# A change to a kernel

A Trainium2 kernel in Tile for eight cores. Each change is traced through the code before it is run; then its result is given, and at the end why.

## The inputs

From the reference program:

~~~python
D_MODEL = 1024
BATCH = 1
SEQ = 256
DEPTH = 2
D_MIX = D_MODEL
HEAD_DIM = 64
RWKV_WIDTH = D_MIX // 2
RWKV_HEADS = RWKV_WIDTH // HEAD_DIM
MOBA_WIDTH = D_MIX - RWKV_WIDTH
MOBA_HEADS = MOBA_WIDTH // HEAD_DIM
DECAY_LORA = 64
ICLR_LORA = 64
GATE_LORA = 128
RWKV_PROJ = 3 * RWKV_WIDTH + DECAY_LORA + ICLR_LORA + GATE_LORA
MOBA_PROJ = 3 * MOBA_WIDTH
D_PROJ = RWKV_PROJ + MOBA_PROJ
LNX_EPS = 64e-5
MOBA_BLOCK = 256
MOBA_TOPK = 3
MOBA_Q_CHUNK = 16
REL_BUCKETS = 32
REL_MAX_DISTANCE = 1024
MEM_LEN = 256
XATTN_HEADS = 4
XATTN_HEAD_DIM = D_MODEL // XATTN_HEADS
D_FF = ((8 * D_MODEL // 3 + 127) // 128) * 128
FFN_RES_WEIGHT = 0.5
NORM_EPS = 1e-6
kernel_name = "hybrid_rwkv7_moba_macaron"
_drawn_inputs = setup_float32
def setup_float32(seed: int = 0) -> dict:
    key = jax.random.key(0)
    ks = iter(jax.random.split(key, 40))
    f32 = jnp.float32
    def nrm(shape, scale):
        return scale * jax.random.normal(next(ks), shape, f32)
    def dense(fan_in, fan_out):
        return nrm((DEPTH, fan_in, fan_out), fan_in ** -0.5)
    def gain(n):
        return 1.0 + nrm((DEPTH, n), 0.02)
    W = RWKV_WIDTH
    return {
        "x": nrm((BATCH, SEQ, D_MODEL), 1.0),
        "mem": nrm((BATCH, MEM_LEN, D_MODEL), 1.0),
        "rel_bias": nrm((MOBA_HEADS, REL_BUCKETS), 0.5),
        "final_norm_g": 1.0 + nrm((D_MODEL,), 0.02),
        "ffn1_norm_g": gain(D_MODEL),
        "ffn1_w_in": dense(D_MODEL, 2 * D_FF),
        "ffn1_w_out": dense(D_FF, D_MODEL),
        "mix_norm_g": gain(D_MODEL),
        "w_mix_in": dense(D_MODEL, D_PROJ),
        "w_mix_out": dense(D_MIX, D_MODEL),
        "rwkv_mu": jax.random.uniform(next(ks), (DEPTH, RWKV_PROJ), f32),
        "rwkv_w0": jnp.linspace(-6.0, -1.0, W, dtype=f32)[None, :] + nrm((DEPTH, W), 0.1),
        "rwkv_w_up": nrm((DEPTH, DECAY_LORA, W), 0.5 * DECAY_LORA ** -0.5),
        "rwkv_a0": nrm((DEPTH, W), 0.1),
        "rwkv_a_up": dense(ICLR_LORA, W),
        "rwkv_g_up": dense(GATE_LORA, W),
        "rwkv_k_k": 0.85 + nrm((DEPTH, W), 0.02),
        "rwkv_k_a": 1.0 + nrm((DEPTH, W), 0.02),
        "rwkv_r_k": nrm((DEPTH, RWKV_HEADS, HEAD_DIM), 0.1),
        "rwkv_ln_g": gain(W),
        "rwkv_ln_b": nrm((DEPTH, W), 0.02),
        "xattn_norm_g": gain(D_MODEL),
        "mem_norm_g": gain(D_MODEL),
        "xattn_w_q": dense(D_MODEL, D_MODEL),
        "xattn_w_kv": dense(D_MODEL, 2 * D_MODEL),
        "xattn_w_o": dense(D_MODEL, D_MODEL),
        "ffn2_norm_g": gain(D_MODEL),
        "ffn2_w_in": dense(D_MODEL, 2 * D_FF),
        "ffn2_w_out": dense(D_FF, D_MODEL),
    }
def setup_float32(seed=0):
    import zlib
    import numpy as np
    out = dict(_drawn_inputs(seed))
    spreads = {}
    factors = {'final_norm_g': 3.007,
     'ffn1_norm_g': 4.018,
     'rwkv_w_up': 2.992,
     'rwkv_a0': 2.693,
     'rwkv_k_k': 8.0,
     'rwkv_k_a': 4.998,
     'rwkv_ln_g': 5.605,
     'rwkv_ln_b': 5.243,
     'xattn_norm_g': 8.0,
     'mem_norm_g': 8.0,
     'ffn2_norm_g': 5.361}
    for name, (base, spread) in spreads.items():
        noise = np.random.default_rng([zlib.crc32(name.encode()), seed]).standard_normal(out[name].shape)
        drawn = base * np.exp(spread * noise) if base else spread * noise
        out[name] = jnp.asarray(drawn.astype(out[name].dtype))
    for name, factor in factors.items():
        out[name] = (out[name] * factor).astype(out[name].dtype)
    return out
def setup_inputs():
    return {k: jnp.asarray(v).astype(jnp.bfloat16) for k, v in setup_float32(0).items()}
~~~

## The kernel

This version passes the check below. Parts that the changes do not touch are left out, as marked.

~~~python
import math
import numpy as np
import concourse.bass as bass
from concourse import mybir
ACT = mybir.ActivationFunctionType
ALU = mybir.AluOpType
AX = mybir.AxisListType
BF = mybir.dt.bfloat16
F16 = mybir.dt.float16
F32 = mybir.dt.float32
I32 = mybir.dt.int32
F32R = mybir.dt.float32r
ALL8 = ("core_a", "core_b", "hbm")
HEAD = ("core_a", "core_b")
GROUPS = [list(range(8))]
FH = 352
DECAY = 0.5 * math.exp(-0.5)
LOG_SHIFT = 18
def input_shard_spec():
    return {
        "x": (None, ALL8, None),
        "mem": (None, "hbm", None),
# ... lines 23 to 55 left out
    oh = np.concatenate([e[:32], cm], 1).astype(np.float32)
# ... lines 57 to 65 left out
def kernel(tc, ins, outs):
    nc = tc.nc
    V, S, T, GP, SP = nc.vector, nc.scalar, nc.tensor, nc.gpsimd, nc.sync
    from contextlib import ExitStack
    with ExitStack() as stk:
        cp = stk.enter_context(tc.tile_pool(name="const", bufs=1))
        wp = stk.enter_context(tc.tile_pool(name="wts", bufs=1))
        ap = stk.enter_context(tc.tile_pool(name="act", bufs=1))
        rp = stk.enter_context(tc.tile_pool(name="rw", bufs=1))
        pp = stk.enter_context(tc.tile_pool(name="ps", bufs=1, space=bass.MemoryType.PSUM))
        dp = stk.enter_context(tc.tile_pool(name="dr", bufs=1, space=bass.MemoryType.DRAM))
        def ps(dt=F32, n=512):
            return pp.tile([128, n], dt, tag="ps", bufs=5, name="ps")
        def pf(dt=F32, n=512):
            return pp.tile([128, n], dt, tag="pf", bufs=2, name="pf")
        def order(a, b, sync=False):
            cls = mybir.DependencyClass.Sync if sync else mybir.DependencyClass.NoSync
            tc.add_manual_dep(a.ins, b.ins.name, mybir.DependencyInfo(cls, mybir.DependencyReason.DATA), reason="order")
            return a
        state = {"tab": None, "pl": None, "last": []}
        def table(name):
            if state["tab"] == name:
                return
            if name == "lnexp":
                i = S.preload_act_table_set("natural_log_exp_and_others")
            else:
                i = S.preload_act_table({"silu": ACT.Silu, "tanh": ACT.Tanh}[name])
            for a in state["last"]:
                order(i, a)
            state["tab"], state["pl"], state["last"] = name, i, []
        def tact(**kw):
            i = order(S.activation(**kw), state["pl"])
            state["last"].append(i)
            return i
        def exchange(dst, src, after=None, **pat):
            with tc.collective(replica_groups=GROUPS, shared_outs=[dst], sems=1) as cc:
                if after is not None:
                    for s in cc.barrier_signals[:1]:
                        tc.add_manual_dep(s, after.ins.name, mybir.DependencyInfo(mybir.DependencyClass.NoSync, mybir.DependencyReason.DATA), reason="order")
                (recv,) = cc.sems
                inc = cc.remote_dma_broadcast_einops(dst, src, remote_sem=recv, **pat)
                cc.wait_inc(recv, inc, acquire=[dst])
        class InOrder:
            on = False
            def __init__(self, eng):
                self.eng, self.last = eng, None
            def __getattr__(self, name):
                f = getattr(self.eng, name)
                def call(*a, **k):
                    i = f(*a, **k)
                    if InOrder.on:
                        if self.last is not None:
                            order(i, self.last)
                        self.last = i
                    else:
                        self.last = None
                    return i
                return call
        def exchange2(dsts, srcs, **pat):
            with tc.collective(replica_groups=GROUPS, shared_outs=list(dsts), sems=len(dsts)) as cc:
                incs = [cc.remote_dma_broadcast_einops(d, s, remote_sem=m, **pat) for d, s, m in zip(dsts, srcs, cc.sems)]
                for d, m, inc in zip(dsts, cc.sems, incs):
                    cc.wait_inc(m, inc, acquire=[d])
        PE = T
        V, S, T, GP = InOrder(V), InOrder(S), InOrder(T), InOrder(GP)
        cf_np, off, ci_np, oh_np = _consts()
        import ml_dtypes
        id_d = nc.inline_tensor(np.eye(128).astype(ml_dtypes.bfloat16), name="id")
        cf_d = nc.inline_tensor(cf_np, name="cf")
        ci_d = nc.inline_tensor(ci_np, name="ci")
        xs = ap.tile([32, 1024], BF, tag="zs", name="xs")
        SP.dma_start(out=xs[:], in_=ins["x"][0])
        identb = cp.tile([128, 128], BF, name="identb")
        nc.scalar.dma_start(out=identb[:], in_=id_d[:, :])
        mem_sb = cp.tile([128, 1024], BF, name="mem_sb")
        nc.scalar.dma_start(out=mem_sb[:], in_=ins["mem"][0])
        gain_rows = cp.tile([88, 128], BF, name="gain_rows")
        r = 0
        gbase = {}
        SP.dma_start(out=gain_rows[0:16, :], in_=ins["ffn1_norm_g"][:, :].flatten().rearrange("(r c) -> r c", c=128))
        for nm in ("ffn1", "mix", "xattn", "ffn2", "mem", "final"):
            gbase[nm] = r
            r += 8 if nm == "final" else 16
        cf = cp.tile([128, cf_np.shape[1]], F32, name="cf_sb")
        pid = SP.partition_id()
        table("lnexp")
        for nm in ("mem", "mix", "xattn", "ffn2", "final"):
            src = ins[nm + "_norm_g"]
            n = 8 if nm == "final" else 16
            a = src[:] if nm == "final" else src[:, :].flatten()
            nc.scalar.dma_start(out=gain_rows[gbase[nm] : gbase[nm] + n, :], in_=a.rearrange("(r c) -> r c", c=128))
        def C(k):
            return cf[:, off[k][0] : off[k][0] + off[k][1]]
        ident = cp.tile([128, 128], F32, name="ident")
        ones = cp.tile([64, 128], F32, name="ones")
        V.memset(ones[:], 1.0)
        ident16 = cp.tile([128, 128], F16, name="ident16")
        onesb = cp.tile([128, 512], BF, name="onesb")
        V.memset(onesb[:], 1.0)
        junk_ps = pp.tile([128, 512], F32, tag="pd", name="junk_ps")
        def warm(n, ref, N=512):
            with tc.high_priority(offset=-300):
                for i in range(n):
                    m = PE.matmul(junk_ps[:, 0:N], lhsT=onesb[:, 0:128], rhs=onesb[:, 0:N], start=True, stop=True)
                    order(m, ref, sync=ref.ins.engine != m.ins.engine)
                    ref = m
        def bias_const(val, nm):
            t = cp.tile([128, 1], F32, name=nm)
            V.memset(t[:], val)
            return t
# ... lines 176 to 179 left out
        DEPTH = 4.0
        def ld_after(ref, big=True, us=1.6, **kw):
            d = SP.dma_start(**kw)
            if ref is not None:
                order(d, ref, sync=True)
                if big and not state.get("free"):
                    j = len(queued)
                    left = DEPTH
                    while j > 0 and left > 0:
                        j -= 1
                        left -= queued[j][1]
                    if left <= 0:
                        order(d, queued[j][0], sync=True)
                    queued.append((d, us))
            for kw in smalls[: 3 if big else 0]:
                ld_after(ref, big=False, **kw)
            del smalls[: 3 if big else 0]
            return d
        def load_ffn(nm, l, pieces=1, tags=("win", "wout"), ref=None, split=False):
            win = wp.tile([128, 8, 2 * FH], BF, tag=tags[0], name="win")
            W = ins[nm + "_w_in"][l]
            step = 8 // pieces
            def piece(q, ref):
                ks = slice(q * step, (q + 1) * step)
                for h in range(2):
                    ld_after(
                        ref,
                        out=win[:, ks, h * FH : (h + 1) * FH],
                        in_=W[q * step * 128 : (q + 1) * step * 128, bass.ds(pid * FH + h * 2816, FH)].rearrange("(k p) n -> p k n", p=128),
                    )
            for q in range(1 if pieces > 1 else pieces):
                piece(q, ref)
            wout = wp.tile([128, 3, 1024], BF, tag=tags[1], name="wout")
            Wo = ins[nm + "_w_out"][l]
            def rest(ref):
                for q in range(1, pieces):
                    piece(q, ref)
                ld_after(ref, out=wout[:, 0:2, :], in_=Wo[0:256, :].rearrange("(k p) n -> p k n", p=128))
                ld_after(ref, out=wout[0:96, 2, :], in_=Wo[256:352, :])
            if not split:
                rest(ref)
                return win, wout
            return win, wout, rest
        def load_mix(l, ref=None, split=0):
            wm = wp.tile([128, 8, 640], BF, tag="wm", bufs=1, name="wm")
            W = ins["w_mix_in"][l]
            def ld(dst, src_off, n, dyn):
                idx = bass.ds(pid * 64 + src_off, n) if dyn else slice(src_off, src_off + n)
                ld_after(ref, us=0.73, out=wm[:, :, dst : dst + n], in_=W[:, idx].rearrange("(k p) n -> p k n", p=128))
            parts = [(128, 512, 64, True), (192, 1600, 64, False), (0, 0, 64, True), (64, 1536, 64, False), (256, 1664, 128, False),
                     (384, 1024, 64, True), (448, 1792, 64, True), (512, 2816, 64, True), (576, 2304, 64, True)]
            for a in parts[: split or 9]:
                ld(*a)
            def rest(r2):
                nonlocal ref
                ref = r2
                for a in parts[split:]:
                    ld(*a)
            return (wm, rest) if split else wm
        def load_mixout(l, ref=None, split=False):
            wo = wp.tile([128, 8, 1024], BF, tag="wmo", bufs=1, name="wmo")
            W = ins["w_mix_out"][l]
            def half(h, ref):
                ld_after(ref, out=wo[64 * h : 64 * h + 64, :, :], in_=W[512 * h : 512 * h + 512, :].rearrange("(r p) n -> p r n", p=64))
            half(0, ref)
            if split:
                return wo, lambda ref: half(1, ref)
            half(1, ref)
            return wo
        def load_xa(l, ref=None):
            xw = wp.tile([128, 16, 512], BF, tag="xaw", name="xaw")
            wq = xw[:, 0:4, :].rearrange("p a (b n) -> p (a b) n", n=256)
            wkv = xw[:, 4:12, :].rearrange("p (h a) (b n) -> p h (a b) n", h=2, n=256)
            wo = xw[:, 12:16, :].rearrange("p (h a) n -> p h (a n)", h=2)
            ld_after(ref, out=wq, in_=ins["xattn_w_q"][l].rearrange("(k p) n -> p k n", p=128))
            for h in range(2):
                ld_after(
                        ref,
                    out=wkv[:, h],
                    in_=ins["xattn_w_kv"][l][:, bass.ds((pid // 2) * 256 + 1024 * h, 256)].rearrange("(k p) n -> p k n", p=128),
                )
            ld_after(ref, out=wo, in_=ins["xattn_w_o"][l].rearrange("(k p) n -> p k n", p=128))
            return wq, wkv, wo
        *f10, f10_rest = load_ffn("ffn1", 0, 2, split=True)
        SP.dma_start(out=cf[:], in_=cf_d[:, :])
        ffn_w = {("ffn1", 0): f10}
        masks = cp.tile([128, 768], I32, name="masks")
        hrows = cp.tile([22, 128], BF, name="hrows")
        V.memset(hrows[:], 0.0)
        lora = cp.tile([128, 2, 3, 64], BF, name="lora")
        relb = cp.tile([32, 1], BF, name="relb")
        oh = ap.tile([32, 1022], F32, tag="big4", name="oh")
        def late_loads(ref):
            def sd(**kw):
                smalls.append(kw)
            mu = ins["rwkv_mu"]
            def hv_ld(row, col, src):
                sd(out=hrows[row : row + 2, col : col + src.shape[1]], in_=src)
            hv_ld(0, 0, mu[:, bass.ds(pid * 64, 64)])
            hv_ld(0, 64, mu[:, 1536:1600])
            hv_ld(2, 0, mu[:, bass.ds(pid * 64 + 512, 64)])
            hv_ld(2, 64, mu[:, 1600:1664])
            hv_ld(4, 0, mu[:, 1664:1792])
            hv_ld(6, 0, mu[:, bass.ds(pid * 64 + 1024, 64)])
            for i, nm in enumerate(("w0", "a0", "k_k", "k_a", "r_k", "ln_g", "ln_b")):
                a = ins["rwkv_" + nm]
                hv_ld(8 + 2 * i, 0, a[:, 0, :] if nm == "r_k" else a[:, :])
            for l in range(2):
                sd(out=lora[64:128, l, 0, :], in_=ins["rwkv_w_up"][l])
                sd(out=lora[64:128, l, 1, :], in_=ins["rwkv_a_up"][l])
                sd(out=lora[:, l, 2, :], in_=ins["rwkv_g_up"][l])
        x = ap.tile([128, 8, 32], F32, tag="x", bufs=2, name="x")
        pt = ps(BF, 1024)
        for k in range(8):
            T.transpose(pt[:, k * 32 : k * 32 + 32], xs[:, k * 128 : k * 128 + 128], identb[0:32, 0:32])
        V.tensor_copy(out=x[:].rearrange("p k t -> p (k t)"), in_=pt[:, 0:256])
        gv = cp.tile([128, 88], F32, name="gv")
        pg = ps(BF, 1024)
        T.transpose(pg[:, 0:16], gain_rows[0:16, :], identb[0:16, 0:16])
        V.tensor_copy(out=gv[:, 0:16], in_=pg[:, 0:16])
        V.tensor_copy(out=ident16[:], in_=identb[:])
        V.tensor_copy(out=ident[:], in_=identb[:])
        nid16 = cp.tile([128, 128], F16, name="nid16")
        V.tensor_scalar(out=nid16[:], in0=identb[:], scalar1=-16.0, scalar2=None, op0=ALU.mult)
        def gain(nm, l):
            b = gbase[nm] + 8 * l
            return gv[:, b : b + 8]
        def rstd_of(x):
            table("lnexp")
            sq = ap.tile([128, 8, 32], BF, tag="sq", name="sq")
# ... lines 310 to 315 left out
            rs = ap.tile([128, 32], F32, tag="rs", name="rs")
# ... lines 317 to 319 left out
        def norm(x, g, lo=False, dt=F16, nxt=None, hook=None):
            xg = ap.tile([128, 2, 4, 32], F32, tag="xg", name="xg")
            for hf in range(2):
                state["xg"] = V.tensor_tensor(out=xg[:, hf], in0=x[:, 4 * hf : 4 * hf + 4], in1=g[:, 4 * hf : 4 * hf + 4, None].to_broadcast([128, 4, 32]), op=ALU.mult)
            rs = rstd_of(x)
            rb = rs[:, None, :].to_broadcast([128, 4, 32])
            n = 2 if lo else 1
            h = ap.tile([128, 2, n, 4, 32], dt, tag=f"h{n}{dt}", name="h")
            for hf in range(2):
                if lo:
                    V.tensor_tensor(out=xg[:, hf], in0=xg[:, hf], in1=rb, op=ALU.mult)
                    S.copy(out=h[:, hf, 0], in_=xg[:, hf])
# ... lines 332 to 334 left out
            if hook:
                hook(state["last"][-1])
            if nxt:
                table(nxt)
                if nxt == "silu":
                    warm(14 if lo else 6, i)
            return h, i
        def gather_h(h):
            n = h.shape[2]
            e = [ap.tile([128, 8, n, 4, 32], F16, tag=f"hr{hf}", name="hall") for hf in range(2)]
            exchange2([a[:].rearrange("p r n k t -> p r (n k t)") for a in e], [h[:, hf].rearrange("p n k t -> p (n k t)") for hf in range(2)], repeat="R p f -> S p R f")
            return e
        def ffn(x, nm, l, lo, window=None, hook=None):
            win, wout = ffn_w[(nm, l)]
            h, ref = norm(x, gain(nm, l), lo, nxt="silu", hook=hook)
            h = gather_h(h)
            if window:
                window(ref)
            n = 2 if lo else 1
            act = ap.tile([128, n, 3, 256], F16, tag="actv", name="act")
            pj = [ps() for _ in range(3)]
            ms = (128, 128, 96)
            for hf in range(2):
                for j, m in enumerate(ms):
                    for h2 in range(2):
                        c0 = h2 * FH + j * 128
# ... lines 361 to 368 left out
            for j, m in enumerate(ms):
                p = pj[j]
                sg = ap.tile([128, 256], F32, tag="sg", bufs=2, name="sg")
# ... lines 372 to 379 left out
            snd = [ap.tile([128, 8, 4, 32], dt, tag=f"snd{hf}", name="snd") for hf in range(2)]
# ... lines 381 to 396 left out
            rcv = [ap.tile([128, 8, 128], dt, tag=f"rcv{hf}", name="rcv") for hf in range(2)]
# ... lines 398 to 404 left out
            xn = ap.tile([128, 8, 32], F32, tag="x", bufs=2, name="x")
            for hf in range(2):
                xf, xo = (a[:, 4 * hf : 4 * hf + 4].rearrange("p k t -> p (k t)") for a in (xn, x))
                r = rcv[hf]
                if lo:
                    if hf == 0:
                        t2 = ap.tile([128, 2, 4, 128], F32, tag="big4", name="t1")
# ... lines 412 to 414 left out
                else:
                    p = ps()
                    for r_ in range(8):
                        state["sum_mm"] = T.matmul(p[:, 0:128], lhsT=ident16[:], rhs=r[:, r_, :], start=r_ == 0, stop=r_ == 7)
                    red = p[:, 0:128]
                i = V.scalar_tensor_tensor(out=xf, in0=red, scalar=0.5, in1=xo, op0=ALU.mult, op1=ALU.add)
            warm(2, i)
            return xn
        def proj_out(x, wt, rhs):
            xn = ap.tile([128, 8, 32], F32, tag="x", bufs=2, name="x")
            for hf in range(2):
                po = ps()
                for ft in range(4):
                    f0 = (4 * hf + ft) * 128
                    for r_ in range(8):
                        mm = T.matmul(po[:, ft * 32 : ft * 32 + 32], lhsT=wt[:, r_, f0 : f0 + 128], rhs=rhs(r_), start=r_ == 0, stop=r_ == 7)
                xf, xo = (a[:, 4 * hf : 4 * hf + 4].rearrange("p k t -> p (k t)") for a in (xn, x))
                V.tensor_tensor(out=xf, in0=po[:, 0:128], in1=xo, op=ALU.add)
            return xn, mm
        memT = cp.tile([128, 8, 128], F32, name="memT")
        def mem_prep(ref):
            junk = ap.tile([128, 1024], F32, tag="snd0", name="junk")
            ms = ap.tile([128, 1], F32, tag="ms", name="ms")
            order(S.activation(out=junk[:], in_=mem_sb[:], func=ACT.Square, accum_out=ms[:]), ref)
            tact(out=ms[:], in_=ms[:], func=ACT.Ln, scale=1.0 / 1024, bias=eps_rms[:])
            tact(out=ms[:], in_=ms[:], func=ACT.Exp, scale=-0.5)
            mn = ap.tile([128, 1024], F32, tag="snd1", name="mn")
            V.tensor_scalar(out=mn[:], in0=mem_sb[:], scalar1=ms[:], scalar2=None, op0=ALU.mult)
            for q in range(2):
                p = pf()
                for k in range(4):
                    T.transpose(p[:, k * 128 : k * 128 + 128], mn[:, (4 * q + k) * 128 : (4 * q + k + 1) * 128], ident)
                S.copy(out=memT[:, 4 * q : 4 * q + 4, :].rearrange("p k m -> p (k m)"), in_=p[:])
        def xa_kv(l, w, lo, ref):
            wq, wkv, wo = w
            n = 2 if lo else 1
            mh = ap.tile([128, 2, 8, 128], F16, tag="mh", name="mh")
            g = gain("mem", l)[:, :, None].to_broadcast([128, 8, 128])
            if lo:
                mf = ap.tile([128, 8, 128], F32, tag="mf", name="mf")
                V.tensor_tensor(out=mf[:], in0=memT[:], in1=g, op=ALU.mult)
                S.copy(out=mh[:, 0], in_=mf[:])
                V.tensor_tensor(out=mh[:, 1], in0=mf[:], in1=mh[:, 0], op=ALU.subtract)
            else:
                order(V.tensor_tensor(out=mh[:, 0], in0=memT[:], in1=g, op=ALU.mult), state["in_mm"])
            kT = ap.tile([128, 2, 2, 128], F16, tag="kT", name="kT")
            vT = ap.tile([128, 2, 128], F16, tag="vT", name="vT")
            for h in range(2):
                p = pf()
                for d in range(2):
                    for q in range(n if h == 0 else 1):
                        for k in range(8):
                            kv = T.matmul(
                                p[:, d * 128 : d * 128 + 128], lhsT=wkv[:, h, k, d * 128 : d * 128 + 128], rhs=mh[:, q, k, :],
                                start=q == 0 and k == 0, stop=q == (n if h == 0 else 1) - 1 and k == 7,
                            )
                            order(kv, ref)
                pv = p[:, 0:256].rearrange("p (d m) -> p d m", d=2)
                if h == 0:
                    S.copy(out=kT[:, 0], in_=pv)
                    if lo:
                        V.tensor_tensor(out=kT[:, 1], in0=pv, in1=kT[:, 0], op=ALU.subtract)
                else:
                    S.copy(out=vT[:], in_=pv)
            return kT, vT, wq, wo, n
        def xa_wq(kT, vT, wq, wo, n):
            wqT = ap.tile([128, 2, 1024], BF, tag="wqT", name="wqT")
# ... lines 482 to 493 left out
        def z_table(vT, wo, ref):
            zs = ap.tile([128, 1024], F16, tag="zs", name="zs")
            for q in range(2):
                p = ps()
                for d in range(2):
                    T.matmul(p[:], lhsT=vT[:, d, :], rhs=wo[:, d, q * 512 : q * 512 + 512], start=d == 0, stop=d == 1)
                if q == 0:
                    order(V.tensor_copy(out=zs[:, 0:512], in_=p[:]), ref)
                else:
                    order(S.copy(out=zs[:, 512:1024], in_=p[:]), state["exp"])
            return zs
        def xa_tables(kT, vT, wqT, wo, n, ref):
            lo = n == 2
            zs = z_table(vT, wo, ref)
            gs = ap.tile([128, n, 8, 128], F16, tag="gs", name="gs")
# ... lines 509 to 533 left out
        def gather_tables(gs, zs, n):
            G = [wp.tile([128, 8, 8, 128], F16, tag="xaw" if e else "G0", name=f"G{e}") for e in range(n)]
            Z = wp.tile([128, 8, 1024], F16, tag="Z", name="Z")
            dst = [g[:].rearrange("p r k m -> p r (k m)") for g in G] + [Z[:]]
            src = [gs[:, e].rearrange("p k m -> p (k m)") for e in range(n)] + [zs[:]]
            with tc.collective(replica_groups=GROUPS, shared_outs=dst, sems=1, stream="tables") as cc:
                (recv,) = cc.sems
                inc = sum(cc.remote_dma_broadcast_einops(d, s, remote_sem=recv, repeat="R p f -> S p R f") for d, s in zip(dst, src))
                cc.wait_inc(recv, inc, acquire=dst)
            return G, Z
        def xattn(x, l, G, Z):
# ... lines 545 to 547 left out
            h = ap.tile([128, 2, n_, 4, 32], F16, tag=f"h{n_}{F16}", name="h")
            sq = ap.tile([128, 8, 32], BF, tag="sq", name="sq")
            if lo:
                xg = ap.tile([128, 2, 4, 32], F32, tag="xg", name="xg")
# ... lines 552 to 574 left out
            rs = ap.tile([128, 1], F32, tag="rs4", name="rs4")
            table("lnexp")
            tact(out=rs[:], in_=pss[:, 0:1], func=ACT.Ln, scale=1.0 / 1024, bias=eps_rms[:])
            tact(out=rs[:], in_=rs[:], func=ACT.Exp, scale=-0.5)
            mx = ap.tile([128, 1], F32, tag="xamx", name="mx")
            V.tensor_reduce(out=mx[:], in_=lg[:, 0:256], axis=AX.X, op=ALU.max, negate=True)
            V.tensor_tensor(out=mx[:], in0=mx[:], in1=rs[:], op=ALU.mult)
            e = ap.tile([128, 256], F32, tag="xae", name="e")
            sm = ap.tile([128, 1], F32, tag="xasm", name="sm")
            S.activation(out=e[:], in_=lg[:, 0:256], func=ACT.Exp, bias=mx[:], scale=rs[:], accum_out=sm[:])
            V.reciprocal(out=sm[:], in_=sm[:])
            p16 = ap.tile([128, 256], F16, tag="xap", name="p16")
# ... lines 587 to 590 left out
            pT = ap.tile([128, 2, 128], F16, tag="xpT", name="xpT")
            V.tensor_copy(out=pT[:].rearrange("p c q -> p (c q)"), in_=pt_[:, 0:256])
            return proj_out(x, Z, lambda r_: pT[:, r_ % 2, 32 * (r_ // 2) : 32 * (r_ // 2) + 32])[0]
        biasT = cp.tile([128, 384], BF, name="biasT")
        def bias_prep():
            rb32 = cp.tile([32, 1], F32, name="rb32")
            V.tensor_copy(out=rb32[:], in_=relb[:])
            p = pf()
            T.matmul(p[0:1, 0:511], lhsT=rb32[:], rhs=oh[:, 0:511], start=True, stop=True)
            row = rp.tile([1, 512], F32, tag="AR", name="brow")
            V.memset(row[:], 0.0)
            V.tensor_tensor(out=row[:, 0:511], in0=p[0:1, 0:511], in1=oh[0:1, 511:1022], op=ALU.add)
            bd = dp.tile([1, 512], F32, name="bd")
            nc.scalar.dma_start(out=bd[:], in_=row[:])
            rev = rp.tile([128, 384], F32, tag="BK", name="brev")
            b = bd[:]
            nc.scalar.dma_start(out=rev[:, 0:128], in_=bass.AP(b.tensor, b.offset + 128, [[1, 128], [1, 128]]))
            nc.scalar.dma_start(out=rev[:, 128:384], in_=bass.AP(b.tensor, b.offset, [[1, 128], [1, 256]]))
            return rev
        def bias_fin(rev):
            p = pf()
            order(T.matmul(p[:, 0:384], lhsT=C("anti"), rhs=rev[:], start=True, stop=True), state["out_mm"])
            S.copy(out=biasT[:], in_=p[:, 0:384])
        hv = cp.tile([128, 22], F32, name="hv")
        hvd = cp.tile([128, 20], F32, name="hvd")
        rkm = cp.tile([64, 2, 64], BF, name="rkm")
        def gain_prep():
            pg = pf(BF, 1024)
            T.transpose(pg[:, 0:88], gain_rows[:], identb[0:88, 0:88])
            V.tensor_copy(out=gv[:, 16:88], in_=pg[:, 16:88])
        def hv_prep():
            p = pf(BF, 1024)
            order(T.transpose(p[:, 0:22], hrows[:], identb[0:22, 0:22]), state["in_mm"])
            V.tensor_copy(out=hv[:], in_=p[:, 0:22])
            V.tensor_scalar(out=hvd[:, 0:8], in0=hv[:, 0:8], scalar1=-1.0, scalar2=1.0, op0=ALU.mult, op1=ALU.add)
            V.tensor_scalar(out=hvd[:, 8:12], in0=hv[:, 8:12], scalar1=0.5, scalar2=None, op0=ALU.mult)
            V.tensor_scalar(out=hvd[:, 12:14], in0=hv[:, 14:16], scalar1=0.5, scalar2=None, op0=ALU.mult)
            V.tensor_scalar(out=hvd[:, 14:16], in0=hv[:, 14:16], scalar1=-0.5, scalar2=1.0, op0=ALU.mult, op1=ALU.add)
            V.tensor_scalar(out=hvd[:, 18:20], in0=hv[:, 12:14], scalar1=0.5, scalar2=None, op0=ALU.mult)
            V.tensor_scalar(out=hvd[:, 16:18], in0=hv[:, 12:14], scalar1=-1.0, scalar2=None, op0=ALU.mult)
            for l in range(2):
                V.tensor_copy(out=rkm[:, l, :], in_=hv[0:64, 16 + l : 17 + l].to_broadcast([64, 64]))
        eighth = bias_const(0.125, "eighth")
        identr = cp.tile([128, 128], F32R, name="identr")
        V.tensor_copy(out=identr[:], in_=identb[:])
        centr = cp.tile([64, 64], F32R, name="centr")
        V.tensor_copy(out=centr[:], in_=C("cent")[0:64, :])
        Lx = cp.tile([64, 2, 129], F32, name="Lx")
        GP.memset(Lx[:, :, 0:1], 0.0)
        ndt = [cp.tile([128, 2, 128], F16, name=f"nd{c}") for c in range(2)]
        mBt = [cp.tile([128, 128], F16, name=f"mB{c}") for c in range(2)]
        ct = [cp.tile([128, 2, 128], F16, name=f"ct{c}") for c in range(2)]
        mKt = [cp.tile([128, 2, 128], F16, name=f"mK{c}") for c in range(2)]
        for t_ in ndt + mBt + mKt + ct:
            GP.memset(t_[:], 0.0)
        def mix(x, l, wm, prep, window, window2):
            h, ref = norm(x, gain("mix", l), nxt="tanh")
            h = gather_h(h)
            if l == 1:
                prep = xa_wq(*prep)
            prep = xa_tables(*prep, ref)
            G, Z = gather_tables(*prep)
            InOrder.on = True
            def proj(out, c0, m, ks=range(8)):
                for k in ks:
                    i = T.matmul(out, lhsT=wm[:, k, c0 : c0 + m], rhs=h[k // 4][:, :, 0, k % 4, :], start=k == 0, stop=k == 7)
                    state["proj"] = i
            def vec(i):
                return hv[0:64, i + l : i + l + 1]
            def t64(tag, dt=F32):
                return rp.tile([64, 256], dt, tag=tag, name=tag)
            def c2(a):
                return a.rearrange("p (c t) -> p c t", c=2)
            def vev(out, in_):
                V.tensor_copy(out=out, in_=in_)
            def sev(out, in_):
                S.copy(out=out, in_=in_)
            def f2(t_):
                return t_[:].rearrange("p a t -> p (a t)")
            def w16(nm, c, n=2):
                return rp.tile([128, n, 128], F16, tag=f"{nm}{c}", name=nm)
            sh = [rp.tile([128, 256], F32R if i == 3 else F32, tag=f"s{i}", name=f"s{i}") for i in range(4)]
            s0, s1, s2, s3 = sh
            s3f = s3[:].bitcast(F32)
            def shift_a(i, pr):
                S.activation(out=sh[i][:], in_=pr, func=ACT.Copy, scale=hvd[:, 2 * i + l : 2 * i + l + 1])
            def shift_b(i, pr):
                s_ = sh[i][:].bitcast(F32) if i == 3 else sh[i]
                V.scalar_tensor_tensor(out=sh[i][:, 1:256], in0=pr[:, 0:255], scalar=hv[:, 2 * i + l : 2 * i + l + 1], in1=s_[:, 1:256], op0=ALU.mult, op1=ALU.add)
            lo16 = rp.tile([128, 3, 256], F16, tag="lo16", name="lo16")
            hz, ha, sk, kp, F = t64("hz"), t64("ha"), t64("kp"), t64("kq"), t64("kkr")
            sq = rp.tile([64, 256], BF, tag="sqb", name="sqb")
            EP = rp.tile([64, 2, 129], F32, tag="EP", name="EP")
            EN = rp.tile([64, 2, 128], F32, tag="EN", name="EN")
            AR = rp.tile([64, 2, 2, 128], F32R, tag="AR", name="AR")
            BK = rp.tile([64, 2, 2, 128], F32R, tag="BK", name="BK")
            nx = rp.tile([128, 2], F32, tag="nx", name="nx")
            nr = rp.tile([128, 2], F32R, tag="nr", name="nr")
            def scan(c):
                V.tensor_tensor_scan(out=Lx[:, c, 1:129], data0=c2(hz[:])[:, c], data1=ones[:], initial=0.0, op0=ALU.add, op1=ALU.add)
            def en(c):
                S.activation(out=EN[:, c], in_=Lx[:, c, 1:129], func=ACT.Exp, scale=DECAY)
            def ep(c):
                S.activation(out=EP[:, c], in_=Lx[:, c], func=ACT.Exp, scale=-DECAY)
# ... lines 695 to 729 left out
            def f_a(c):
                V.scalar_tensor_tensor(out=F2[:, c], in0=ks_[:, c], scalar=hvd[0:64, 18 + l : 19 + l], in1=EN[:, c], op0=ALU.mult, op1=ALU.mult)
            def f_b(c):
                V.scalar_tensor_tensor(out=F2[:, c], in0=c2(ha[:])[:, c], scalar=1.0, in1=F2[:, c], op0=ALU.add, op1=ALU.mult)
            def b_(c):
                V.tensor_tensor(out=BK[:, c, 0, :], in0=F2[:, c], in1=pkn[0:64, 256 + 128 * c : 384 + 128 * c], op=ALU.mult)
            def a_(c, e):
                e.tensor_tensor(out=AR[:, c, 0, :], in0=c2(sk[:])[:, c], in1=EP[:, c, 0:128], op=ALU.mult)
            def r_(c, e):
                e.tensor_tensor(out=AR[:, c, 1, :], in0=c2(s0[0:64])[:, c], in1=EP[:, c, 1:129], op=ALU.mult)
# ... lines 740 to 762 left out
            def prod(c):
                P1[c] = ps()
                T.matmul(P1[c][:, 0:128], lhsT=AR[:, c, 0, :], rhs=BK[:, c, 0, :], start=True, stop=True)
                T.matmul(P1[c][:, 128:384], lhsT=BK[:, c, 0, :], rhs=ARf[c], start=True, stop=True)
            def msk(c):
                V.copy_predicated(out=f2(ndt[c]), mask=masks[:, 0:256], data=P1[c][:, 0:256])
            def plus(c):
                IN[c] = rp.tile([128, 128], F16, tag=f"IN{c}", name="IN")
                V.tensor_tensor(out=IN[c][:], in0=ndt[c][:, 1, :], in1=ident16[:], op=ALU.add)
            def rest_masks(c):
                V.copy_predicated(out=ct[c][:], mask=masks[:, 256:512].rearrange("p (a t) -> p a t", a=2), data=P1[c][:, None, 128:256].to_broadcast([128, 2, 128]))
                V.copy_predicated(out=mBt[c][:], mask=masks[:, 640:768], data=P1[c][:, 256:384])
            vf = rp.tile([64, 256], F16, tag="vf", name="vf")
            qk = rp.tile([128, 2, 256], F16, tag="qk", name="qk")
# ... lines 777 to 787 left out
            def two(la, ra, lb, rb, addi=None):
                p = ps()
                T.matmul(p[:, 0:128], lhsT=la, rhs=ra, start=True, stop=addi is None)
                if addi is not None:
                    T.matmul(p[:, 0:128], lhsT=ident16[:], rhs=ident16[:], start=False, stop=True)
                T.matmul(p[:, 128:256], lhsT=lb, rhs=rb, start=True, stop=addi is None)
                if addi is not None:
                    T.matmul(p[:, 128:256], lhsT=ident16[:], rhs=addi, start=False, stop=True)
                return p[:, 0:256]
            def square(c):
                return two(ndt[c][:, 1, :], ndt[c][:, 0, :], ndt[c][:, 0, :], ndt[c][:, 1, :])
            def pair1(c):
                return two(n2[c][:, 1, :], n2[c][:, 0, :], n2[c][:, 0, :], IN[c][:], IN[c][:])
            def finish_(c):
                return two(q[c][:, 1, :], q[c][:, 0, :], q[c][:, 0, :], q[c][:, 1, :])
            def off_diag(c, lv):
                return two(ct[c][:, lv, :], X[c][:, 0, :], X[c][:, 0, :], ct[c][:, lv, :])
            def pair2(c, swap):
                e, et = E[c][:, 0, :], E[c][:, 1, :]
                a, b = (e, et) if swap else (et, e)
                return two(a, b, e, X[c][:, 1, :], X[c][:, 1, :])
            def step(f, tag, e0, e1, dst):
                for c, e in ((0, e0), (1, e1)):
                    p = f(c)
                    dst[c] = w16(tag, c)
                    e(f2(dst[c]), p)
            def kprod(c):
                p = ps()
                T.matmul(p[:, 0:256], lhsT=BK[:, c, 1, :], rhs=ARf[c], start=True, stop=True)
                V.copy_predicated(out=f2(mKt[c]), mask=masks[:, 512:768], data=p[:, 0:256])
            Vt = rp.tile([128, 2, 64], F16, tag="Vt", name="Vt")
            vm = rp.tile([128, 2, 64], F16, tag="vm", name="vm")
            W = rp.tile([128, 2, 64], F16, tag="W", name="W")
            tg = rp.tile([128, 256], F32, tag="tg", name="tg")
            bk16 = rp.tile([64, 2, 128], F16, tag="bk16", name="bk16")
            a16 = rp.tile([64, 128], F16, tag="a16", name="a16")
            rk16 = t64("rk16", F16)
            BKt = rp.tile([128, 3, 64], F16, tag="BKt", name="BKt")
            mx = [ap.tile([128, 1], F32, tag=f"m{i}mx", name="mx") for i in range(2)]
            sm = [ap.tile([128, 1], F32, tag=f"m{i}sm", name="sm") for i in range(2)]
            ex = [ap.tile([128, 128 * i + 128], F32, tag=f"m{i}e", name="e") for i in range(2)]
            P_ = [ap.tile([128, 128 * i + 128], F16, tag=f"m{i}p", name="p16") for i in range(2)]
# ... lines 830 to 858 left out
            def smax(i):
                V.tensor_reduce(out=mx[i][:], in_=lgs[i], axis=AX.X, op=ALU.max, negate=True)
            def sexp(i):
                S.activation(out=ex[i][:], in_=lgs[i], func=ACT.Exp, bias=mx[i][:], accum_out=sm[i][:])
            def snorm(i):
                V.reciprocal(out=sm[i][:], in_=sm[i][:])
                V.tensor_scalar(out=P_[i][:], in0=ex[i][:], scalar1=sm[i][:], scalar2=None, op0=ALU.mult)
# ... lines 866 to 886 left out
            Q0 = rp.tile([128, 64], F16, tag="Q0", name="Q0")
# ... lines 888 to 898 left out
            U = rp.tile([128, 64], F16, tag="U", name="U")
# ... lines 900 to 903 left out
            H = rp.tile([128, 128], F16, tag="H", name="H")
# ... lines 905 to 911 left out
            S1 = rp.tile([64, 64], F16, tag="S1", name="S1")
# ... lines 913 to 920 left out
            R1 = rp.tile([64, 128], F16, tag="R1", name="R1")
# ... lines 922 to 930 left out
            ysend = rp.tile([128, 8, 32], F16, tag="ysend", name="ysend")
            ysq, rn = rp.tile([64, 256], BF, tag="sqb", name="sqb"), t64("kkr")
            cs = [slice(128 * c, 128 * c + 128) for c in range(2)]
            def t_sq(c):
                S.activation(out=ysq[:, cs[c]], in_=py[c][0:64, 0:128], func=ACT.Square)
            def t_var(c):
                p = ps()
                T.matmul(p[0:64, 0:128], lhsT=onesb[0:64, 0:64], rhs=ysq[:, cs[c]], start=True, stop=True)
                tact(out=rn[:, cs[c]], in_=p[0:64, 0:128], func=ACT.Ln, scale=1.0 / 64, bias=eps_ln[0:64])
                tact(out=rn[:, cs[c]], in_=rn[:, cs[c]], func=ACT.Exp, scale=-0.5)
            def t_g(c):
                V.tensor_tensor(out=g1[:, cs[c]], in0=py[c][0:64, 0:128], in1=g1[:, cs[c]], op=ALU.mult)
            def t_y(c):
                V.tensor_tensor(out=g1[:, cs[c]], in0=g1[:, cs[c]], in1=rn[:, cs[c]], op=ALU.mult)
                return V.tensor_tensor(out=ysend[0:64, 4 * c : 4 * c + 4].rearrange("p s t -> p (s t)"), in0=g1[:, cs[c]], in1=h1[:, cs[c]], op=ALU.add)
            t_sq(0)
            pT = rp.tile([128, 384], F16, tag="mpT", name="mpT")
# ... lines 948 to 961 left out
            yall = rp.tile([128, 8, 32], F16, tag="yall", name="yall")
            exchange(yall[:], ysend[:], after=pool_done, rearrange="R p S f -> S p R f")
            warm(8, y_done, 256)
            xn, mm = proj_out(x, w["mo"], lambda r_: yall[:, r_, :])
            window(mm)
# ... lines 967 to 969 left out
        def win_f1_0(ref):
            state["free"] = True
            f10_rest(ref)
            late_loads(ref)
            w["xa"] = load_xa(0, ref)
            w["mo"] = load_mixout(0, ref)
        def win_m_0(ref):
            *ffn_w[("ffn2", 0)], w["f2r"] = load_ffn("ffn2", 0, ref=ref, split=True)
        def win_x_0(ref):
            w["f2r"](ref)
            w["mix"], w["mix_rest"] = load_mix(1, ref, 5)
        def win_f2_0(ref):
            ffn_w[("ffn1", 1)] = load_ffn("ffn1", 1, tags=("G0", "Z"), ref=ref)
        def win_f1_1(ref):
            w["xa"] = load_xa(1, ref)
        def win_m_1(ref):
            ffn_w[("ffn2", 1)] = load_ffn("ffn2", 1, ref=ref)
        wins = {("f1", 0): win_f1_0, ("m", 0): win_m_0, ("x", 0): win_x_0, ("f2", 0): win_f2_0,
                ("f1", 1): win_f1_1, ("m", 1): win_m_1, ("x", 1): lambda ref: None, ("f2", 1): None}
        def hook0(ref):
            order(nc.scalar.dma_start(out=relb[:], in_=ins["rel_bias"].rearrange("a b -> b a")), ref)
            order(nc.scalar.dma_start(out=oh[:], in_=nc.inline_tensor(oh_np, name="oh")[:, :]), ref)
            with tc.high_priority(offset=-100):
                gain_prep()
                mem_prep(ref)
                w["rev"] = bias_prep()
        for l in range(2):
            if l == 0:
                table("lnexp")
            x = ffn(x, "ffn1", l, l == 0, wins[("f1", l)], hook0 if l == 0 else None)
            with tc.high_priority(offset=-100):
                if l == 0:
                    hv_prep()
                    bias_fin(w["rev"])
                prep = xa_kv(l, w["xa"], l == 0, state["out_mm"])
                if l == 0:
                    prep = xa_wq(*prep)
            x, G, Z = mix(x, l, w["mix"], prep, wins[("m", l)], wins[("x", l)])
            x = xattn(x, l, G, Z)
            x = ffn(x, "ffn2", l, False, wins[("f2", l)])
        g = gain("final", 0)
        xg = ap.tile([128, 2, 4, 32], F16, tag="xg", name="xgf")
        sq = ap.tile([128, 8, 32], BF, tag="sq", name="sq")
        table("lnexp")
        for hf in range(2):
            ks = slice(4 * hf, 4 * hf + 4)
            V.tensor_tensor(out=xg[:, hf], in0=x[:, ks], in1=g[:, ks, None].to_broadcast([128, 4, 32]), op=ALU.mult)
            S.activation(out=sq[:, ks], in_=x[:, ks], func=ACT.Square)
        pss, pfs = ps(), [ps(F16, 1024) for _ in range(2)]
        for k in range(8):
# ... lines 1020 to 1022 left out
        rs = ap.tile([32, 1], F32, tag="rsf", name="rsf")
        tact(out=rs[:], in_=pss[0:32, 0:1], func=ACT.Ln, scale=1.0 / 1024, bias=eps_rms[0:32])
        tact(out=rs[:], in_=rs[:], func=ACT.Exp, scale=-0.5)
        fin = [ap.tile([32, 512], BF, tag=f"fin{hf}", name="fin") for hf in range(2)]
        fall = [wp.tile([32, 8, 512], BF, tag="G0" if hf else "Z", name="fall") for hf in range(2)]
        V.tensor_scalar(out=fin[0][:], in0=pfs[0][0:32, 0:512], scalar1=rs[:], scalar2=None, op0=ALU.mult)
# ... lines 1029 to 1034 left out
~~~

## The check

Each version is built for the chip and then run in the instruction-level simulator with its race detector on. The run must end, and the outputs must be finite and agree with the reference within bounds. A version can fail by a data race, a semaphore race, a deadlock, NaN or inf, wrong values, a read of memory that it has not written, or a refusal by the build. The simulator fills memory that was never written with NaN and refuses most reads of bytes that still belong to an earlier tile. Tile gives a tile its slot at its first write; tiles of one tag take their slots in the order in which the code first writes them, while other ready work may be reordered; a deadlock over slots is found when the kernel is built.

## Change 1, to the kernel above

~~~diff
--- before.py
+++ after.py
@@ -149,11 +149,6 @@
         cf = cp.tile([128, cf_np.shape[1]], F32, name="cf_sb")
         pid = SP.partition_id()
         table("lnexp")
-        for nm in ("mem", "mix", "xattn", "ffn2", "final"):
-            src = ins[nm + "_norm_g"]
-            n = 8 if nm == "final" else 16
-            a = src[:] if nm == "final" else src[:, :].flatten()
-            nc.scalar.dma_start(out=gain_rows[gbase[nm] : gbase[nm] + n, :], in_=a.rearrange("(r c) -> r c", c=128))
         def C(k):
             return cf[:, off[k][0] : off[k][0] + off[k][1]]
         ident = cp.tile([128, 128], F32, name="ident")
@@ -211,15 +206,16 @@
                 piece(q, ref)
             wout = wp.tile([128, 3, 1024], BF, tag=tags[1], name="wout")
             Wo = ins[nm + "_w_out"][l]
+            def mid():
+                for q in range(1, pieces):
+                    piece(q, None)
             def rest(ref):
-                for q in range(1, pieces):
-                    piece(q, ref)
                 ld_after(ref, out=wout[:, 0:2, :], in_=Wo[0:256, :].rearrange("(k p) n -> p k n", p=128))
                 ld_after(ref, out=wout[0:96, 2, :], in_=Wo[256:352, :])
             if not split:
                 rest(ref)
                 return win, wout
-            return win, wout, rest
+            return win, wout, mid, rest
         def load_mix(l, ref=None, split=0):
             wm = wp.tile([128, 8, 640], BF, tag="wm", bufs=1, name="wm")
             W = ins["w_mix_in"][l]
@@ -260,8 +256,7 @@
                 )
             ld_after(ref, out=wo, in_=ins["xattn_w_o"][l].rearrange("(k p) n -> p k n", p=128))
             return wq, wkv, wo
-        *f10, f10_rest = load_ffn("ffn1", 0, 2, split=True)
-        SP.dma_start(out=cf[:], in_=cf_d[:, :])
+        *f10, f10_mid, f10_rest = load_ffn("ffn1", 0, 2, split=True)
         ffn_w = {("ffn1", 0): f10}
         masks = cp.tile([128, 768], I32, name="masks")
         hrows = cp.tile([22, 128], BF, name="hrows")
@@ -269,6 +264,9 @@
         lora = cp.tile([128, 2, 3, 64], BF, name="lora")
         relb = cp.tile([32, 1], BF, name="relb")
         oh = ap.tile([32, 1022], F32, tag="big4", name="oh")
+        SP.dma_start(out=relb[:], in_=ins["rel_bias"].rearrange("a b -> b a"))
+        SP.dma_start(out=oh[:], in_=nc.inline_tensor(oh_np, name="oh")[:, :])
+        f10_mid()
         def late_loads(ref):
             def sd(**kw):
                 smalls.append(kw)
@@ -337,7 +335,7 @@
             if nxt:
                 table(nxt)
                 if nxt == "silu":
-                    warm(14 if lo else 6, i)
+                    warm(6, i)
             return h, i
         def gather_h(h):
             n = h.shape[2]
@@ -432,12 +430,12 @@
                 V.tensor_tensor(out=xf, in0=po[:, 0:128], in1=xo, op=ALU.add)
             return xn, mm
         memT = cp.tile([128, 8, 128], F32, name="memT")
-        def mem_prep(ref):
+        def mem_prep(ref, mid):
             junk = ap.tile([128, 1024], F32, tag="snd0", name="junk")
             ms = ap.tile([128, 1], F32, tag="ms", name="ms")
             order(S.activation(out=junk[:], in_=mem_sb[:], func=ACT.Square, accum_out=ms[:]), ref)
             tact(out=ms[:], in_=ms[:], func=ACT.Ln, scale=1.0 / 1024, bias=eps_rms[:])
-            tact(out=ms[:], in_=ms[:], func=ACT.Exp, scale=-0.5)
+            mid(tact(out=ms[:], in_=ms[:], func=ACT.Exp, scale=-0.5))
             mn = ap.tile([128, 1024], F32, tag="snd1", name="mn")
             V.tensor_scalar(out=mn[:], in0=mem_sb[:], scalar1=ms[:], scalar2=None, op0=ALU.mult)
             for q in range(2):
@@ -596,7 +594,7 @@
             rb32 = cp.tile([32, 1], F32, name="rb32")
             V.tensor_copy(out=rb32[:], in_=relb[:])
             p = pf()
-            T.matmul(p[0:1, 0:511], lhsT=rb32[:], rhs=oh[:, 0:511], start=True, stop=True)
+            warm(4, T.matmul(p[0:1, 0:511], lhsT=rb32[:], rhs=oh[:, 0:511], start=True, stop=True))
             row = rp.tile([1, 512], F32, tag="AR", name="brow")
             V.memset(row[:], 0.0)
             V.tensor_tensor(out=row[:, 0:511], in0=p[0:1, 0:511], in1=oh[0:1, 511:1022], op=ALU.add)
@@ -616,7 +614,7 @@
         rkm = cp.tile([64, 2, 64], BF, name="rkm")
         def gain_prep():
             pg = pf(BF, 1024)
-            T.transpose(pg[:, 0:88], gain_rows[:], identb[0:88, 0:88])
+            order(T.transpose(pg[:, 0:88], gain_rows[:], identb[0:88, 0:88]), state["in_mm"])
             V.tensor_copy(out=gv[:, 16:88], in_=pg[:, 16:88])
         def hv_prep():
             p = pf(BF, 1024)
@@ -974,7 +972,7 @@
             w["xa"] = load_xa(0, ref)
             w["mo"] = load_mixout(0, ref)
         def win_m_0(ref):
-            *ffn_w[("ffn2", 0)], w["f2r"] = load_ffn("ffn2", 0, ref=ref, split=True)
+            *ffn_w[("ffn2", 0)], _, w["f2r"] = load_ffn("ffn2", 0, ref=ref, split=True)
         def win_x_0(ref):
             w["f2r"](ref)
             w["mix"], w["mix_rest"] = load_mix(1, ref, 5)
@@ -986,12 +984,16 @@
             ffn_w[("ffn2", 1)] = load_ffn("ffn2", 1, ref=ref)
         wins = {("f1", 0): win_f1_0, ("m", 0): win_m_0, ("x", 0): win_x_0, ("f2", 0): win_f2_0,
                 ("f1", 1): win_f1_1, ("m", 1): win_m_1, ("x", 1): lambda ref: None, ("f2", 1): None}
+        def more_loads(ref):
+            for nm in ("mem", "mix", "xattn", "ffn2", "final"):
+                a = ins[nm + "_norm_g"]
+                n = 8 if nm == "final" else 16
+                a = a[:] if nm == "final" else a[:, :].flatten()
+                order(nc.scalar.dma_start(out=gain_rows[gbase[nm] : gbase[nm] + n, :], in_=a.rearrange("(r c) -> r c", c=128)), ref)
+            order(nc.scalar.dma_start(out=cf[:], in_=cf_d[:, :]), ref)
         def hook0(ref):
-            order(nc.scalar.dma_start(out=relb[:], in_=ins["rel_bias"].rearrange("a b -> b a")), ref)
-            order(nc.scalar.dma_start(out=oh[:], in_=nc.inline_tensor(oh_np, name="oh")[:, :]), ref)
             with tc.high_priority(offset=-100):
-                gain_prep()
-                mem_prep(ref)
+                mem_prep(ref, more_loads)
                 w["rev"] = bias_prep()
         for l in range(2):
             if l == 0:
@@ -999,6 +1001,7 @@
             x = ffn(x, "ffn1", l, l == 0, wins[("f1", l)], hook0 if l == 0 else None)
             with tc.high_priority(offset=-100):
                 if l == 0:
+                    gain_prep()
                     hv_prep()
                     bias_fin(w["rev"])
                 prep = xa_kv(l, w["xa"], l == 0, state["out_mm"])
~~~

### Trace

1. Hunks in diff order.
   - Top: the loop of five `nc.scalar.dma_start` calls into `gain_rows[16:88]` is removed.
   - `load_ffn`: the second input piece leaves `rest` for a new closure `mid`, which calls `piece(q, None)`; the split return now has four values.
   - The unpack becomes `*f10, f10_mid, f10_rest`, and `SP.dma_start(out=cf[:], in_=cf_d[:, :])` is removed there.
   - `relb` and `oh` (tag `big4`) are now loaded from SP at top level, followed by `f10_mid()`.
   - `norm`: `warm(14 if lo else 6, i)` becomes `warm(6, i)`.
   - `mem_prep(ref, mid)`: `mid` is called on the Exp activation.
   - `bias_prep`: `warm(4, ...)` follows the bias matmul (`junk_ps`, tag `pd`).
   - `gain_prep`: its transpose is ordered after `state["in_mm"]`.
   - `win_m_0`: the unpack gains a `_`.
   - `more_loads(ref)` issues the five gain loads and the `cf` load on the ACT queue; `hook0` passes it to `mem_prep` and no longer loads `relb` or `oh`, nor calls `gain_prep`.
   - Main loop: `gain_prep()` runs after the first `ffn`.

2. `gain_rows[16:88]`. Writer: `more_loads`, traced inside `hook0`, inside the first `ffn`. Reader: `T.transpose(pg[:, 0:88], gain_rows[:], ...)` in `gain_prep`, traced after that `ffn` returns. Row counts: `gbase` is ffn1 0, mix 16, xattn 32, ffn2 48, mem 64, final 80; the five loads cover 16..31, 32..47, 48..63, 64..79, 80..87, and rows 0..15 come from the kept SP load. Is any of `gv[:, 16:88]` read earlier? The first `ffn` uses `gain("ffn1", 0)`, columns 0..7, copied at top level from `pg[:, 0:16]`. `mem_prep` uses no gain. `gain("mem", 0)` is in `xa_kv`, after `gain_prep()`. `gain("mix", 0)` is later still. Every write precedes its read in traced order, so dependencies are recorded.

3. `load_ffn` with pieces 2: step = 4. `piece(0, ref)` fills `win[:, 0:4]` in two column halves, 0..351 and 352..703; `mid` runs q = 1 and fills `win[:, 4:8]` from rows 512..1023. With `ref` None, `ld_after` skips the ordering and `queued`, but still visits `smalls[:3]`. Does that list hold anything? `sd` appends only in `late_loads`, called by `win_f1_0`, later. The list's own definition falls in an omitted part, but earlier `piece(0, None)` calls use it on the same path. Nothing is lost.

4. Callers with pieces 1: `range(1, 1)` is empty, so leaving `mid` uncalled for `("ffn2", 0)` omits no piece. `*ffn_w[("ffn2", 0)], _, w["f2r"]` takes win and wout, then mid, then rest. The non-split callers still get `win, wout`. All of `win` is loaded for them by `piece(0)` with step 8. Shapes agree.

5. `relb` and `oh`: both tiles are created just above their new DMAs. `relb` [32, 1] takes an HBM view with a and b swapped, the same source expression as before. `oh` is [32, 1022] F32, first write of `big4`. Does another `big4` tile come before its readers? The visible one is `t1`, in the tail of the `lo` ffn; `bias_prep`, with both `oh` readers, is traced in `norm`'s hook, ahead of it. So `oh` is released before `t1` needs the slot, in traced order.

6. `mem_prep`: `tact` returns the result of `order`, which returns `a`, the activation. `more_loads` then makes each `nc.scalar` DMA follow it with a NoSync edge. Both sit on ACT, and a DMA waiting there for issue needs nothing produced by a later instruction. `a.ins` exists on DMA objects, as the old `hook0` used the same form. No loop of waits appears from these edges alone.

7. `warm(4, T.matmul(...))`: `T` returns the instruction; `ref.ins.engine` equals PE, so the edge is NoSync. The four matmuls write `junk_ps` from `onesb`, each with start and stop, in a bank of its own tag. The bias bank in `pf` is untouched: the Trainium skill's PSUM page puts a `first_mm` clear within the bank of its own output. The reduction from 14 to 6 only removes scratch matmuls.

8. `pf` slots (2): the new visible first-write order is two `mem_prep` tiles, the bias row, `gain_prep`, `hv_prep`, `bias_fin`. `gain_prep` waits for `state["in_mm"]`, set in an unseen part of `ffn` that has already been traced. `hv_prep` has the same wait. Each earlier `pf` tile is drained by a copy or add that does not wait for `in_mm` in the printed lines. That question shows no cycle.

9. `cf`. Writer before the change: the SP DMA directly after `load_ffn("ffn1", 0, ...)`, at top level. Writer now: the last line of `more_loads`, run only when `hook0` is called from `norm` in the first iteration of `for l in range(2)`. Who reads `cf` through `C(k)`? `bias_fin` reads `C("anti")`, after the first `ffn`: in order. The other printed reader is `V.tensor_copy(out=centr[:], in_=C("cent")[0:64, :])`. Is it inside a function called later? It stands at the indentation of `eighth = bias_const(...)` and `identr = cp.tile(...)`, outside `hv_prep`, which ends with the `rkm` loop. It therefore executes while the body of `kernel` is traced, before `def mix` and before the main loop.

10. Consequence of step 9. At the trace point of the `centr` copy, no printed instruction has written `cf`. Dependencies follow traced order, so the copy gets no read-after-write edge on the DMA; instead the later DMA gets a write-after-read edge on the copy. The copy is thus forced ahead of the load on every schedule. The copy takes `C("cent")` rows 0..63 from bytes that this kernel never wrote. Could another write supply them? The tile was created once, `cf_sb`, in a pool with bufs 1, and the removed DMA was its only printed write ahead of the copy.

11. What surfaces first: the source tile is read before any first write, and the slot is given at a first write. Either the tool rejects that read or the simulator finds filler NaN in it; both are the unwritten-read fault. NaN in `centr` reaching the outputs would come only after.

12. Weighing. Steps 2 to 8 close without a fault on the printed lines. Step 9 is certain on every schedule, since the traced order itself places the read of `cf` before its load. The forecast is a failure by reading memory not yet written, at the `centr` copy; NaN on the way is the next candidate if the read itself is let through.

Verdict before the run: it reads memory that it has not written, or goes out of bounds (chance of passing: 3 in 100).

### Result

The version read memory that it had not written, or went out of bounds.

~~~text
concourse.bass_interp.WorkerFailure: Worker process crashed during simulation: 1 (exit code 1), 3 (exit code 1), 4 (exit code 1), 6 (exit code 1), 7 (exit code 1), 8 (exit code 1)
Worker 1 raised RuntimeError: Attempt to read data for sbuf tensor cf_sb_119 (id: 10) accessed memory that's uninitialized
(The other workers' errors are in this exception's `raised`, and on stderr.)
~~~

## Trying a fix

Steps 9 and 10 found this fault: worker 1's message, that `cf_sb_119` (id 10) "accessed memory that's uninitialized", names the tile behind `cf`, read by the `centr` copy ahead of its load in `more_loads`. The repair must trace that copy after the load and before `mix`.

~~~diff
--- before.py
+++ after.py
@@ -633,5 +633,4 @@
         V.tensor_copy(out=identr[:], in_=identb[:])
         centr = cp.tile([64, 64], F32R, name="centr")
-        V.tensor_copy(out=centr[:], in_=C("cent")[0:64, :])
         Lx = cp.tile([64, 2, 129], F32, name="Lx")
         GP.memset(Lx[:, :, 0:1], 0.0)
@@ -1005,4 +1004,5 @@
                     hv_prep()
                     bias_fin(w["rev"])
+                    V.tensor_copy(out=centr[:], in_=C("cent")[0:64, :])
                 prep = xa_kv(l, w["xa"], l == 0, state["out_mm"])
                 if l == 0:
~~~

The first `ffn` traces `more_loads` through its hook, so the moved copy now takes a read-after-write dependency on the `cf` load. It still precedes `mix`, and both layers keep the one `centr` tile. No tile, slot or byte is added. The remaining risks are a left-out reader of `cf` or of `gv[:, 16:88]` traced too early, and a fault in the moved loads that the first stop hid; both look small. Chance of passing: 88 in 100.

The patched version passed the check.

The run confirms that the copy, traced after the `cf` load, no longer reads unwritten bytes, and that the forecast's two risks did not show; the patched version was not run on a chip. The patch cures the fault and undoes no line of the change. It gives up only the copy's place ahead of the first `ffn`. The change's other hunks passed together, and none was tested alone.

## Why change 1 failed

The deciding rule is that a read is ordered only behind writes traced before it; a write traced later is ordered behind the read. It comes from the dependency tracking over each tile's access history, and the message bears it out. Before the change, the SP load of `cf` was traced ahead of the copy and protected it.

On a chip, not run, the copy would take whatever SBUF holds, and no printed line refills `centr`, so wrong values are likely; its uses are left out.

The trace in hindsight. The forecast was right. Steps 9 and 10 decided it, and they hold. The message settles the doubt in step 11: the read itself is refused, as uninitialised memory, before any NaN is reported. The patched version keeps the other moves (gains, `relb`, `oh`, `f10_mid`, the warm counts), so what steps 2 to 8 conclude of them met no fault in the simulator. Step 3 rested on the unseen definition of `smalls`, and step 8 on unseen lines that set `state["in_mm"]`. The message names the tile but not the instruction; that the `centr` copy was the reader is borne out by the patched version, which passed with that copy alone moved.

To carry over. When a load of a packed constant tile moves into a hook or a later function, list every reader of that tile, including one-off copies made through a helper such as `C(k)` at top level, and check that each is traced after the load's new place.
